# A change to a kernel

A Trainium2 kernel in raw Bass. Each change is traced through the code before it is run; then its result is given, and at the end why.

## The inputs

From the reference program:

~~~python
D_MODEL = 1024
BATCH = 1
SEQ = 512
DEPTH = 2
GRID_W = 64
CTX_LEN = 256
N_MIXERS = 2
N_FNET_LAYERS = (DEPTH + 1) // 2
N_RWKV_LAYERS = DEPTH // 2
N_VRES_LAYERS = N_RWKV_LAYERS - 1
FNET_GROUPS = 4
FNET_GROUP_DIM = D_MODEL // FNET_GROUPS
HEAD_SIZE = 64
N_HEADS = D_MODEL // HEAD_SIZE
D_DECAY_LORA = 64
D_AAA_LORA = 64
D_MV_LORA = 32
D_GATE_LORA = 128
N_DIRS = 2
N_EXPERTS = 16
D_EXPERT = 1024
CAPACITY_FACTOR = 2
NORM_EPS = 1e-6
LNX_EPS = 64e-5
HEAD_DIM = 64
N_GROUP_HEADS = 4
GROUP_WIDTH = N_GROUP_HEADS * HEAD_DIM
MIX_WIDTH = 4 * GROUP_WIDTH
MLA_Q_RANK = 256
MLA_KV_RANK = 128
MLA_NOPE = 64
MLA_ROPE = 32
MLA_V = 64
SWA_KV_HEADS = 2
SWA_WINDOW = 128
IDX_HEADS = 8
IDX_DIM = 32
DSA_TOPK = 256
FOX_HEADS = 4
D_FF = 4 * D_MODEL
ROPE_THETA = 10000.0
Q_BLOCK = 128
EPS = 1e-6
IN_WIDTH = sum(IN_SPLITS)
_drawn_inputs = setup_inputs
def setup_inputs(seed=0):
    out = dict(first_inputs(seed))
    for name, value in second_inputs(seed + 1).items():
        if name != "x":
            out[name + "_2"] = value
    return out
def setup_inputs(seed=0):
    import zlib
    import numpy as np
    out = dict(_drawn_inputs(seed))
    spreads = {}
    factors = {'ada_b': 3.033,
     'fnet_bo': 7.535,
     'rw_w1': 3.38,
     'rw_w2': 3.361,
     'rw_lnx_b': 8.0,
     'mla_q_norm_2': 8.0,
     'mla_kv_norm_2': 5.794,
     'swa_sinks_2': 8.0,
     'fox_b_f_2': 3.88}
    for name, (base, spread) in spreads.items():
        noise = np.random.default_rng([zlib.crc32(name.encode()), seed]).standard_normal(out[name].shape)
        drawn = base * np.exp(spread * noise) if base else spread * noise
        out[name] = __import__('jax').numpy.asarray(drawn.astype(out[name].dtype))
    for name, factor in factors.items():
        out[name] = (out[name] * factor).astype(out[name].dtype)
    return out
~~~

## The kernel

This version passes the check below. Parts that the changes do not touch are left out, as marked.

~~~python
import concourse.bass as bass
from concourse import mybir
from contextlib import ExitStack, contextmanager
import itertools
import math
import numpy as np
D = 1024
KT = D // 128
NX, NC = 512, 256
NE = 16
CAPX, CAPC = 2 * NX // NE, 2 * NC // NE
FILL = CAPX + CAPC
# ... lines 13 to 20 left out
HEADS = 4
# ... lines 22 to 27 left out
for _name, _w in [("c", 16), ("ada_b", 96), ("norm_g", 32), ("fnet_bo", 8), ("final_g", 8), ("mix", 48),
                  ("rwp", 81), ("router", 256), ("layer2", 54), ("final2", 8)]:
    VEC[_name] = (_n, _n + _w)
# ... lines 31 to 34 left out
for _name, _w in [("ident", 128), ("ones", 128), ("headones", 128), ("iota_row", CAPX), ("rows", 6),
                  ("chunk", 780), ("level", 12 * CH), ("strict", 2 * CH), ("incl", 2 * CH),
                   ("eye2", CH)]:
    TAB1[_name] = (_n, _n + _w)
# ... lines 39 to 42 left out
for _name, _w in [("cos64", 512), ("sin64", 512), ("cos32", 512), ("sin32", 512), ("rot64", 128), ("rot32", 128),
                  ("causal", 512), ("hide", 256), ("hidden", 512), ("upto", 512)]:
    TAB2[_name] = (_n, _n + _w)
# ... lines 46 to 49 left out
for _name, _w in [("C", 2 * 129), ("S", 2 * 128), ("cx", 2 * 257), ("cc", 129), ("sx", 2 * 255), ("sc", 127), ("alt", 386), ("w128", 1024)]:
    FN[_name] = (_n, _n + _w)
    _n += _w
assert _n <= 4096
PER = {
    "expert_ctx": dict(slab=12, fed=1),
    "expert": dict(slab=6, more=6, fed=1),
# ... lines 57 to 62 left out
for _d in range(2):
    _a = 1 - _d
    _zs = iter([("z", _a, _j) for _j in range(1, NCH)])
# ... lines 66 to 68 left out
    RK_PE += [("L", _d, _l, _g) for _l in range(LOOPED) for _g in range(2)]
# ... lines 70 to 75 left out
    _zs = iter([("z", _a, _j) for _j in range(1, NCH - 1)])
# ... lines 77 to 85 left out
    LV_DVE += [("T", _d, 0, _b) for _b in range(3)] + [("T", _d, _l, _g) for _l in range(1, LEVELS + 1) for _g in range(2)]
    LV_ACT += [("mv", _d, 2)] + [("HT", _d, _l, _g) for _l in range(1, LEVELS) for _g in range(2)]
    LV_POOL += [("ni", _d, _b) for _b in range(3)]
# ... lines 89 to 92 left out
for _name in RK_PE:
    _k, _rest = _name[0], _name[1:]
    if _k == "pre":
        RK_READ[_name] = {(1, 0)[_rest[1]]: [("act", (("pw", "pwc")[_rest[1]], _rest[0]))],
                          (5, 2)[_rest[1]]: [("act", (("pa", "pac")[_rest[1]], _rest[0]))]}
    elif _k == "z":
        RK_READ[_name] = {6: [("dve", _name)]} if _rest[1] < 11 else {}
        if _rest[1] == GC:
            RK_READ[_name][7] = [("dve", ("yf", _rest[0]))]
    elif _k == "kv":
        RK_READ[_name] = {(3, 0, 3)[_rest[1]]: [("dve", ("bc",) + _rest)]}
        if _rest[1]:
            RK_READ[_name][(None, 2, 4)[_rest[1]]] = [("dve", ("y",) + _rest)]
    elif _k in ("bc", "y"):
        RK_READ[_name] = {}
    elif _k == "sb":
        RK_READ[_name] = {_b: [("act", ("nt",) + _rest), ("act", ("ba",) + _rest)] for _b in (4, 5)}
    elif _k == "sk":
        RK_READ[_name] = {_b: [("dve", ("kt",) + _rest)] for _b in (0, 1)}
    elif _k == "L":
        _d, _l, _g = _rest
        RK_READ[_name] = {4 * _g + _b: [("lvd", ("T", _d, _l + 1, _g))] if _b < 2 else [("lva", ("HT", _d, _l + 1, _g))] for _b in range(4)}
    elif _k == "HT":
        RK_READ[_name] = {(2, 0)[_rest[2]] + _b: [("lvd", ("T", _rest[0], LEVELS, _rest[2]))] for _b in range(2)}
    else:
        _by = {"mean": ("dve", ("cen",)), "gate": ("dve", ("res",)), "x0": ("lvd", ("T", _rest[0], 0, _rest[-1]) if _k == "x0" else ())}
        _by.update({"mv": ("lva", _name)} if _rest[-1:] == (2,) else {})
        _by.update({_q: ("dve", _name) for _q in ("ar", "bonus")})
        RK_READ[_name] = {RK_BANK[_k][_rest[-1] if _rest else 0]: [_by.get(_k, ("act", _name))]}
RK_FREE, _last = {}, {}
for _before in (1, 0):
    for _name in RK_PE:
        RK_FREE[_name] = {_b: [(_e, _s, _was - _before) for _e, _s in _steps] for _b in RK_READ[_name] if _b in _last
                          for _was, _steps in [_last[_b]]}
        for _b, _steps in RK_READ[_name].items():
            _last[_b] = (_before, _steps)
def rk_count(order, p, name):
    return p * len(order) + (len(order) + place_in(order, name))
def lv_count(order, p, name):
    return p * len(order) + place_in(order, name) + LV_FIRST * (order is LV_ACT)
VARIANTS = ("mla", "swa", "fox", "dsa")
ATTENTION = [(_v, _i) for _v in VARIANTS for _i in range(NX // 128)]
AT_PE, AT_DVE, AT_ACT = [], [], []
def _index(i, half):
    return [("ix", i, h) for h in range(4 * half, 4 * half + 4)]
AT_PE += [("vtb", 0), ("vtb", 1), ("x", "cqi0"), ("x", "cqi1"), ("rot", "cqi0"), ("x", "cki"), ("rot", "cqi1"), ("x", "acq0"),
          ("rot", "cki"), ("x", "acq1")] + _index(1, 0) + [("x", "ackv")] + _index(1, 1) + [("x", "akr"), ("ss", 0), ("ss", 1)]
AT_PE += _index(2, 0) + [("x", "bk")] + _index(2, 1) + [("rot", "akr"), ("x", "bq0"), ("rot", "bk")] + _index(3, 0)
# ... lines 141 to 152 stand in the diff
AT_DVE += [("r", "qr0"), ("r", "qr1"), ("r", "bq1"), ("keep", 1), ("keep", 2), ("u", "cq0"), ("u", "cq1"), ("r", "cq0")]
AT_DVE += [("u", "ck0"), ("r", "cq1"), ("u", "ck1"), ("r", "ck0"), ("r", "ck1"), ("keep", 3)] + [("red", 0, _h) for _h in range(HEADS)]
for _u in range(len(ATTENTION)):
    _more = _u + 1 < len(ATTENTION)
    AT_PE += [("T", _u, 0), ("T", _u, 1)] + [("L", _u + 1, 0), ("L", _u + 1, 1)] * _more
    AT_PE += [("T", _u, 2), ("T", _u, 3)] + [("L", _u + 1, 2), ("L", _u + 1, 3)] * _more + [("R", _u), ("A", _u)]
    AT_ACT += [("pt", _u, _h) for _h in range(HEADS)] + [("exp", _u + 1, 0), ("exp", _u + 1, 1)] * _more + [("rb", _u)]
    AT_ACT += [("exp", _u + 1, 2), ("exp", _u + 1, 3)] * _more
    AT_DVE += [("rs", _u)] + [("red", _u + 1, _h) for _h in range(HEADS)] * _more + [("ev", _u)]
TURNED = ["cqi0", "cqi1", "cki", "akr", "bk", "bq0", "qr0", "qr1", "bq1", "cq0", "cq1", "ck0", "ck1"]
AT_BANK, AT_FREE = {}, {}
# ... lines 164 to 170 stand in the diff
    if _name in (("uq", 2), ("uq", 3)):
        _by = ("dve", "u", TURNED[4 + _name[1]])
# ... lines 173 to 178 stand in the diff
    def __init__(self, order):
        self.order, self.last = order, 0
    def next(self, *name):
        at = place_in(self.order, name)
        n, self.last = at - self.last, at
        assert n > 0, name
        return n
    def one(self, *name):
        n = self.next(*name)
        assert n == 1, name
        return n
    def rest(self):
        n, self.last = len(self.order) - self.last, 0
        return n
class Tally:
    def __init__(self):
        self.n = 0
        self.loops = []
    def at(self, more=0):
        v = self.n + more
        for i, per in self.loops:
            v = i * per + v
        return v
EX_PE = {
    True: ["xs0", "xs1", "xsc", "putx", "putc", "g0", "u0", "g1", "T0", "u1", "T1", "d0", "d1",
           "sx0", "sx1", "sx2", "sx3", "sc0", "sx4", "sx5", "sx6", "sx7", "sc1"],
    False: ["xs0", "xs1", "putx", "g0", "u0", "g1", "T0", "u1", "T1", "d0", "d1"] + [f"sx{_f}" for _f in range(8)],
# ... lines 206 to 234 left out
class Side:
    def __init__(self, eng, K):
        self.eng, self.K = eng, K
        self.t = {k: Tally() for k in ("slab", "filled", "fed", "asked", "answered", "nd", "na", "np", "more")}
        self.bank, self.width = 0, 8
# ... lines 240 to 247 left out
        self.bank = 0
# ... lines 249 to 256 left out
    def source(self):
        return "more" if self.doubled and (self.t["slab"].n + self.t["more"].n) % (2 * RING) >= RING else "slab"
    def slot(self):
        name = self.source()
        return self.t[name].n % RING + (RING if name == "more" else 0)
# ... lines 262 to 272 left out
    def loop(self, name, turns):
        first = {k: t.n for k, t in self.t.items()}
        with self.eng.Fori(0, turns) as i:
            for k, t in self.t.items():
                t.loops.append((i, PER.get(name, {}).get(k, 0)))
            yield i
            for k, t in self.t.items():
                t.loops.pop()
                got = t.n - first[k]
                if got and got != PER.get(name, {}).get(k, 0):
                    self.K.wrong.add((name, k, got))
                if got:
                    t.n = first[k] + PER.get(name, {}).get(k, 0) * turns
def build(nc, slabs_d, vecs_d, tabs1_d, tabs2_d, aux_d, lora_d, x_d, ctx_d, out_d, kv_d):
    f32 = mybir.dt.float32
    ALU = mybir.AluOpType
    ACT = mybir.ActivationFunctionType
    AX = mybir.AxisListType.X
    stack = ExitStack()
    with stack:
        def sb(name, shape):
            return stack.enter_context(nc.sbuf_tensor(name, shape, f32))
        def sem(name):
            return stack.enter_context(nc.semaphore(name))
        ring = [sb(f"ring{s}", [128, KT, HALF]) for s in range(RING)]
        resx, resc = sb("resx", [128, KT, NX]), sb("resc", [128, KT, NC])
        hx, hc = sb("hx", [128, KT, NX]), sb("hc", [128, KT, NC])
        vecs, tabs1 = sb("vecs_sb", [128, NVEC]), sb("tabs1_sb", [128, NTAB1])
        mod = sb("mod", [128, 2, 6, KT, 2])
        mods = mod[:, :, :, :, :].rearrange("p l j k c -> p (l j k) c")
        cell = sb("cell", [1, 1])[:, :]
        tiny = sb("tiny", [128, 1])[:, :]
# ... lines 305 to 310 stand in the diff
        kv_staged, kv_stored, k_loaded, v_loaded, g_loaded = (sem(n) for n in ("kv_staged", "kv_stored", "k_loaded", "v_loaded", "g_loaded"))
        ex_filled, ex_drained, ex_drained_act = (sem(n) for n in ("ex_filled", "ex_drained", "ex_drained_act"))
        norm_dve, norm_act, norm_pe, norm_pool = (sem(n) for n in ("norm_dve", "norm_act", "norm_pe", "norm_pool"))
        final_squared, gain_squared, final_added, final_summed = (sem(n) for n in ("final_squared", "gain_squared", "final_added", "final_summed"))
        squares_added, early_added = sem("squares_added"), sem("early_added")
        late_summed, late_copied, late_turned, late_placed, late_ready = (sem(n) for n in ("late_summed", "late_copied", "late_turned", "late_placed", "late_ready"))
        mix_filled, mix_drained = sem("mix_filled"), sem("mix_drained")
        ff_pe, ff_act, ff_drained, ff_made, ff_pool, ff_turned = (sem(n) for n in ("ff_pe", "ff_act", "ff_drained", "ff_made", "ff_pool", "ff_turned"))
        tok_filled, tok_drained, rows_stored = (sem(n) for n in ("tok_filled", "tok_drained", "rows_stored"))
        scattered, rows_back, act_steps = (sem(n) for n in ("scattered", "rows_back", "act_steps"))
        index_summed, index_ready, gathered, pool_steps = (sem(n) for n in ("index_summed", "index_ready", "gathered", "pool_steps"))
        slab_used, filled, drained, fed, mix_used = (sem(n) for n in ("slab_used", "filled", "drained", "fed", "mix_used"))
        asked, answered, tables_loaded, aux_loaded, stored = (sem(n) for n in ("asked", "answered", "tables_loaded", "aux_loaded", "stored"))
        class K:
            wrong = set()
            banks = P
        def vec(name):
            return vecs[:, VEC[name][0]:VEC[name][1]]
        def tab(name):
            return tabs1[:, TAB1[name][0]:TAB1[name][1]]
        def cut(whole, at, *shape):
            n = math.prod(shape)
            v = whole[:, at:at + n]
            if len(shape) == 2:
                v = v.rearrange("p (a b) -> p a b", a=shape[0])
            if len(shape) == 3:
                v = v.rearrange("p (a b c) -> p a b c", a=shape[0], b=shape[1])
            return v
# ... lines 339 to 500 left out
        S, o = cut(work, o, HEADS, NX), o + HEADS * NX
        PT, o = cut(work, o, HEADS, NX), o + HEADS * NX
# ... lines 503 to 540 left out
        cumk = rcf.rearrange("p (h n) -> p h n", h=HEADS)
        o = 1536
        aux = hcf[:, 0:o]
        pv, o = cut(hcf, o, 27), o + 32
        lf, o = cut(hcf, o, 4, HEADS), o + 16
        le, o = cut(hcf, o, 4, HEADS), o + 16
        sink, o = cut(hcf, o, HEADS), o + HEADS
        small, t8 = cut(hcf, o, 2), cut(hcf, o + 8, 8)
        o += 16
        lows, sums, esink = ([cut(hcf, o + at + HEADS * j, HEADS) for j in range(2)] for at in (0, 8, 16))
        rstd2, final_inv, final_root = (PT[:, j, :] for j in range(3))
        OT = hx
        VARIANTS_OUT = ("mla", "swa", "dsa", "fox")
        def span(v, i):
            return (128 * max(0, i - 1) if v == "swa" else 0), 128 * (i + 1)
        TURN = {"cqi0": (Fm, 10, 32, None), "cqi1": (Fm, 11, 32, None), "cki": (Fm, 17, 32, None), "akr": (Fm, 16, 32, None),
                "bk": (Fm, 5, 64, None), "bq0": (Fm, 3, 64, -64 ** -0.5), "bq1": (Fm, 4, 64, -64 ** -0.5),
                "qr0": (QR, 0, 32, -96 ** -0.5), "qr1": (QR, 1, 32, -96 ** -0.5), "cq0": (Fm, 6, 64, -64 ** -0.5),
                "cq1": (Fm, 7, 64, -64 ** -0.5), "ck0": (Fm, 8, 64, None), "ck1": (Fm, 9, 64, None)}
        PLAIN = {"acq0": 0, "acq1": 1, "ackv": 2, "dq0": 12, "dq1": 13, "dk0": 14, "dk1": 15}
        def rows_of(h):
            return slice(64 * (h % 2), 64 * (h % 2) + 64)
        def factors(v, h):
            return {"mla": [(QN[:, h // 2, :], KN[:, h // 2, :]), (QR[:, h // 2, :], Fm[:, 16, :])],
                    "swa": [(Fm[:, 3 + h // 2, :], Fm[:, 5, :])], "dsa": [(Fm[:, 6 + h // 2, :], Fm[:, 8 + h // 2, :])],
                    "fox": [(Fm[:, 12 + h // 2, :], Fm[:, 14 + h // 2, :])]}[v]
        def values(v, h):
            return {"mla": (VA, 64 * h), "swa": (VT, 64 * (h % 2)), "dsa": (VT, 128 + 64 * h), "fox": (VT, 384 + 64 * h)}[v]
        def at_done(engine, l, *name):
# ... lines 570 to 576 stand in the diff
            per = {c: len(order[c]) if isinstance(order, dict) else len(order) for c in (True, False)}
            names = order[l == 0] if isinstance(order, dict) else order
            return i * per[l == 0] + (first + (NE // 2 * per[True] if l else 0) + place_in(names, name))
        def ex_pe(l, i, name):
            return ex_count(EX_PE, l, i, name)
        def ex_dve(l, i, name):
            return ex_count(EX_DVE, l, i, name, len(EX_DVE[True]))
        def ex_act(l, i, name):
            return ex_count(EX_ACT, l, i, name)
        def ex_bank(l, name):
            return P[EX_BANK[l == 0][name][0]]
        MIX = {"w": 1, "a": 4, "g": 5, "k": 2, "v": 3, "r": 0}
        LORA = [(0, NC, NX, "w"), (1, 0, NC, "w"), (2, NC, NX, "a"), (3, 0, NC, "a"), (4, NC, NX, "g")]
        WIDE = [(what, half) for what in "kvr" for half in range(2)]
        def wide(what, half):
            if what == "r":
                return [(((2, 3, 0, 1), (6, 7, 2, 3))[half][m4], m4, NC, NX) for m4 in range(4)]
            return [(2 * m4 + q, m4, at, n) for m4 in range(4) for q, (at, n) in enumerate(((NC, NX), (0, NC)))]
        DECAY = -math.exp(-0.5)
        CHUNKED = "p (c n) -> p c n"
        def rk_done(engine, p, *name):
            order = {"pe": RK_PE, "dve": RK_DVE, "act": RK_ACT, "pool": RK_POOL}[engine]
            return {"pe": rk_pe, "dve": rk_dve, "act": rk_act, "pool": rk_pool}[engine], rk_count(order, p, name)
        def lv_done(engine, p, *name):
            order = {"lvd": LV_DVE, "lva": LV_ACT, "lvp": LV_POOL}[engine]
            return {"lvd": lv_dve, "lva": lv_act, "lvp": lv_pool}[engine], lv_count(order, p, name)
        def rk_bank(*name):
# ... lines 604 to 608 left out
        def score_banks(name):
            b = {"sb": 4, "sk": 0}[name]
            return PB[:, b:b + 2, :].rearrange("p x n -> p (x n)")
        def factor_copies(name, kind):
            b, at = {"sb": 4, "sk": 0}[name], {"key": 128, "a": 384}[kind]
            return PB[:, b:b + 2, at:at + 128].rearrange("p x (c n) -> p x c n", c=2)
        PAIRED = "p (q i) n -> p q i n"
        def level_banks(kind, g):
            b = {"H": (0, 4), "HT": (2, 6), "last": (2, 0)}[kind][g]
            return PB[:, b:b + 2, 0:3 * CH].rearrange("p x (i n) -> p x i n", i=3)
# ... lines 619 to 711 left out
        def _(pe):
# ... lines 713 to 876 left out
            def moe(l, ctx):
# ... lines 878 to 948 left out
                def experts(i, by_dma=False):
# ... lines 950 to 984 left out
                    def turned(h):
                        bx = bank(f"T{h}x")
                        for q in range(4):
                            m = pe.transpose(bx[:, q * 128:(q + 1) * 128], hidx[:, q * 128:(q + 1) * 128], ident)
                        if ctx:
                            bcx = bank(f"T{h}c")
# ... lines 991 to 1124 left out
            def banks(p, *name, after=()):
# ... lines 1126 to 1128 left out
                for engine in ("dve", "act", "pool"):
                    order = {"dve": RK_DVE, "act": RK_ACT, "pool": RK_POOL}[engine]
                    last = max(((-step[1], place_in(order, step[2:])) for step in list(after) + freed if step[0] == engine), default=None)
                    if last:
                        pe.wait_ge(*rk_done(engine, p + last[0], *order[last[1] - 1]))
                for engine, order in (("lvd", LV_DVE), ("lva", LV_ACT), ("lvp", LV_POOL)):
                    last = max(((-step[1], place_in(order, step[2:])) for step in list(after) + freed if step[0] == engine), default=None)
# ... lines 1136 to 1141 left out
            def turned_inverse(p, d, b):
                out, = banks(p, "x0", d, b, after=[("lvp", 0, "ni", d, b)])
                other, = banks(p, "mv", d, b, after=[("act", 1, "vt", 1), ("dve", 1 - d, "mt", d, b)])
# ... lines 1145 to 1165 left out
            def key_sums(p, h):
                at, n = ((0, NC), (NC, NX))[h]
                out, = banks(p, "kn", h, after=[("act", 0, "kq"), *[("act", 0, "pac", 0)] * (p < 0)])
# ... lines 1169 to 1171 left out
            def head_sums(p, name, x, engine, step):
                out, = banks(p, name, after=[(engine, 0) + step])
                mm(out[:, :], headones, x, 0, 1).then_inc(rk_pe, rk.next(name))
            def gate_product(p):
                pe.wait_ge(g_loaded, p * 16 + 16)
                out, = banks(p, "gate", after=[("act", 0, "var")])
# ... lines 1178 to 1182 left out
            def looped_levels(p, d):
                ts, hs = lv_count(LV_DVE, p, ("T", d, 0, 0)), lv_count(LV_ACT, p, ("HT", d, 1, 0))
                banks(p, "L", d, 0, 0)
# ... lines 1186 to 1192 left out
                for l in range(LOOPED):
                    for g in range(2):
                        rk.one("L", d, l, g)
            def last_level(p, d, g):
                banks(p, "HT", d, LOOPED, g, after=[("lvd", 0, "T", d, LOOPED, g), ("lva", 0, "HT", d, LOOPED, g)])
                level_products(level_banks("last", g), TL, NT[d], g).then_inc(rk_pe, rk.one("HT", d, LOOPED, g))
            def chain(p, d, j):
                c = CHAIN[d][j]
                out = banks(p, "z", d, j, after=[("dve", d, "zi", d) if j == 1 else ("dve", 0, "z", d, j - 1)]
# ... lines 1202 to 1207 left out
            def scores(p, d, b, between=None):
                banks(p, "sb", d, b, after=[("pool", 0, "dec", d, b), ("dve", 0, "ara", d)])
# ... lines 1210 to 1232 left out
            def inverse_times(p, d, b):
                out, = banks(p, "wu", d, b, after=[("lvd", 0, "T", d, LEVELS, int(b > 0)), ("lva" if b == 2 else "act", 0, "mv", d, b)])
# ... lines 1235 to 1242 left out
            def chunk_products(p, d, b, beside=None):
                out, = banks(p, "ar", d, b, after=[("act", 0, "wu", d, b)] + [("pool", 0, "qm", d, b)] * (b > 0))
# ... lines 1245 to 1363 left out
            kept_warm(P[0], 1)
            gate_product(KT)
            kept_warm(P[0], 1)
            pe.wait_ge(*rk_done("dve", KT, "res"))
            me.first_bank()
            me.width = 7
            dense_summed([(Rx[:, 1:KT + 1, :], NX)], [(sqx3, P[7], NX)], 2)
            me.width = 8
            moe(1, False)
            for n, k in enumerate((0, 2, 4, 6, 7)):
                if k < 6:
                    pe.wait_ge(final_added, n + 1)
                else:
                    pe.wait_ge(final_squared, k + 1)
                m = mm(P[0][:, :], ones, sq2[:, k, :], n, 5)
            m.then_inc(norm_pe, me.add("np"))
            for n, k in enumerate((0, 2, 4, 6)):
                pe.wait_ge(final_added, n + 4)
                m = mm(P[7][:, :], ones, sq_gain[:, k, :], n, 4)
            m.then_inc(final_summed, 1)
            kept_warm(P[1], 2)
            me.t["np"].n += 1
            me.t["na"].n += 2 * KT + 1
            me.t["nd"].n += 2 * KT
            def at_ready(l, *name, after=()):
                for engine, order in (("dve", AT_DVE), ("act", AT_ACT)):
                    last = max((place_in(order, step[1:]) for step in list(after) + AT_FREE.get(name, []) if step[0] == engine), default=0)
# ... lines 1391 to 1397 stand in the diff
            with me.loop("layer", 2) as l:
                ak = Steps(AT_PE)
                def product(name, w, c0):
                    out = at_ready(l, "x", name)
                    for k in range(KT):
                        m = mm(out[:, :], w[:, k, c0:c0 + 128], hx[:, k, :], k, KT)
                    m.then_inc(at_pe, ak.one("x", name))
                def by_token(out, w, c0, n, tt):
                    for k in range(KT):
                        m = mm(out, hx[:, k, tt * 128:(tt + 1) * 128], w[:, k, c0:c0 + n], k, KT)
                    return m
                def rotated(name):
                    out = at_ready(l, "rot", name, after=[("dve", "u", name)])
                    mm(out[:, :], tab2(f"rot{TURN[name][2]}"), sines[TURNED.index(name) % 3], 0, 1).then_inc(at_pe, ak.one("rot", name))
                def index_scores(i, half):
                    n = 128 * (i + 1)
                    for h in range(4 * half, 4 * half + 4):
                        out = at_ready(l, "ix", i, h, after=[("dve", "r", "cki")])
                        rows = slice(32 * (h % 4), 32 * (h % 4) + 32)
                        mm(out[:, 0:n], Fm[rows, 10 + h // 4, 128 * i:128 * i + 128], Fm[rows, 17, 0:n], 0, 1).then_inc(at_pe, ak.one("ix", i, h))
                def low_rank(j):
                    out = at_ready(l, "uq", j, after=[("dve", "nrm")])
                    if j < 4:
                        for k in range(2):
                            m = mm(out[:, :], uq[:, k, j * 128:(j + 1) * 128], Fm[:, k, :], k, 2)
                    else:
                        m = mm(out[:, :], ukv[:, (j - 4) * 128:(j - 3) * 128], Fm[:, 2, :], 0, 1)
                    m.then_inc(at_pe, ak.one("uq", j))
                def forgets(h):
                    out = at_ready(l, "fg", h, after=[("dve", "lf", 2)])
# ... lines 1428 to 1430 left out
                def logits(u, pair):
                    v, i = ATTENTION[u]
                    k0, k1 = span(v, i)
                    n = k1 - k0
                    outs = [at_ready(l, "L", u, h) for h in pair]
                    parts = len(factors(v, 0))
                    for part in range(parts):
                        for out, h in zip(outs, pair):
                            q, key = factors(v, h)[part]
                            m = pe.matmul(out[:, 0:n], q[rows_of(h), 128 * i:128 * i + 128], key[rows_of(h), k0:k1], start=(part == 0), stop=(part == parts - 1 and v != "fox"))
                            if part == parts - 1 and v != "fox":
                                m.then_inc(at_pe, ak.one("L", u, h))
                    if v == "fox":
                        for out, h in zip(outs, pair):
                            pe.matmul(out[:, n - 128:n], ident, tab2("hidden")[:, 384:512], start=False, stop=True).then_inc(at_pe, ak.one("L", u, h))
                def turned(u, h):
                    v, i = ATTENTION[u]
                    k0, k1 = span(v, i)
                    out = at_ready(l, "T", u, h, after=[("act", "exp", u, h)])
                    for a in range(0, k1 - k0, 128):
                        m = pe.transpose(out[:, a:a + 128], S[:, h, a:a + 128], ident)
                    m.then_inc(at_pe, ak.one("T", u, h))
                def times_values(u, pair):
# ... lines 1454 to 1456 left out
                    out = at_ready(l, "A", u, after=[("act", "pt", u, h) for h in pair])
# ... lines 1458 to 1464 left out
                def roots_spread(u):
                    out = at_ready(l, "R", u, after=[("dve", "rs", u)])
                    for h in range(HEADS):
                        m = mm(head_place(out, h), sums[u % 2][:, h:h + 1].to_broadcast([128, 64]), ident, 0, 1)
                    m.then_inc(at_pe, ak.one("R", u))
# ... lines 1470 to 1476 left out
                for j in range(2):
                    out = at_ready(l, "vtb", j)
# ... lines 1479 to 1496 left out
                product("akr", w, 0)
                for j, tiles in enumerate(((0, 1), (2,))):
                    out = at_ready(l, "ss", j, after=[("act", "x", "ackv")])
# ... lines 1500 to 1505 left out
                rotated("akr")
# ... lines 1507 to 1510 left out
                uq = aux[:, 0:1024].rearrange("p (k n) -> p k n", k=2)
# ... lines 1512 to 1514 left out
                for j in range(2):
                    out = at_ready(l, "va", j)
# ... lines 1517 to 1520 left out
                product("bq1", w, 384)
                pe.drain().then_inc(slab_used, 1)
                index_scores(3, 1)
                rotated("qr0")
                w = at_slab()
                for tt in range(4):
                    out = at_ready(l, "vta", tt)
                    by_token(out[:, :], w, 0, 512, tt).then_inc(at_pe, ak.one("vta", tt))
                    if tt == 0:
                        rotated("qr1")
                        rotated("bq1")
                    elif tt == 1:
                        forgets(0)
                        forgets(1)
                    elif tt == 2:
                        forgets(2)
                        forgets(3)
                pe.drain().then_inc(slab_used, 1)
                w = at_slab()
                product("cq0", w, 0)
                product("cq1", w, 128)
                rotated("cq0")
                product("ck0", w, 256)
                rotated("cq1")
                product("ck1", w, 384)
                pe.drain().then_inc(slab_used, 1)
                rotated("ck0")
                w = at_slab()
# ... lines 1549 to 1562 stand in the diff
                        logits(u + 1, (0, 1))
                    turned(u, 2)
                    turned(u, 3)
                    if more:
                        logits(u + 1, (2, 3))
                    roots_spread(u)
                    times_values(u, (0, 1))
                    times_values(u, (2, 3)).then_inc(at_pe, ak.one("A", u))
                assert ak.rest() == 0
                pe.wait_ge(*at_done("dve", l, "ev", len(ATTENTION) - 1))
                me.first_bank()
                me.width = 7
                dense_summed([(OT, NX)], [(sq2, P[7], NX)], l * 2 + 3)
                me.width = 8
                me.t["na"].n += 1
                me.t["nd"].n += 2 * KT
                pe.wait_ge(drained, me.first_bank())
                def block_of(n, a, sums, b, ready=None, turned=None, made=None, last=True):
                    def term(name, left, right, each=None):
                        count = left.shape[1]
                        for k in range(count):
                            if each:
                                each(k)
                            m = mm(ff_result(n, name), left[:, k, :], right[:, k, :], k, count)
                            if name == "p3" and k == 0 and last:
                                m.then_inc(slab_used, 1)
                        return m
                    def summed(step):
                        pe.wait_ge(ff_pool, l * (4 * FF) + (4 * n + step))
                        if turned:
                            pe.wait_ge(ff_turned, l * 4 + step)
                    if n >= 2:
                        pe.wait_ge(ff_drained, l * FF + (n - 1))
                    term("p1", a["a11"], b["b11"], ready and ready(0))
                    term("p2", a["a12"], b["b21"], ready and ready(1))
                    summed(1)
                    if made is not None:
# ... lines 1600 to 1634 left out
        def _(act):
# ... lines 1636 to 1684 left out
            def moe(l, ctx):
# ... lines 1686 to 1707 left out
                def experts(i, by_dma=False):
# ... lines 1709 to 1714 left out
                    def turned(h):
                        act.wait_ge(ex_filled, ex_pe(l, i, f"T{h}"))
                        if ctx:
# ... lines 1718 to 1724 left out
                            act.activation(hidTc[:, 4 * h:4 * h + 4, :].rearrange("p (a c) n -> p c a n", a=2),
                                           ex_bank(l, f"T{h}c")[:, 0:256].rearrange("p (c a n) -> p c a n", c=2, a=2), ACT.Copy)
                        act.activation(hidTx[:, 4 * h:4 * h + 4, :], ex_bank(l, f"T{h}x")[:, :].rearrange("p (q n) -> p q n", q=4),
# ... lines 1728 to 1765 left out
            def copied(p, dst, src, *name, scale=1.0):
                act.wait_ge(*rk_done("pe", p, *({"nt": "sb", "ba": "sb"}.get(name[0], name[0]),) + name[1:]))
# ... lines 1768 to 1834 left out
            def level_copies(p, d, l):
                for g in range(2):
                    act.wait_ge(*rk_done("pe", p, "L", d, l - 1, g))
# ... lines 1838 to 1946 left out
            with me.loop("layer", 2) as l:
# ... lines 1948 to 1951 left out
                ak = Steps(AT_ACT)
# ... lines 1953 to 1970 left out
                def exponentials(u, pair):
                    v, i = ATTENTION[u]
                    n = span(v, i)[1] - span(v, i)[0]
                    for h in pair:
                        low = lows[u % 2][:, h:h + 1]
                        act.wait_ge(*at_done("dve", l, "red", u, h))
                        if v == "swa":
                            act.activation(esink[u % 2][:, h:h + 1], pv[:, 19 + h:20 + h], ACT.Exp, bias=low)
                        act.activation(S[:, h, 0:n], at_bank("L", u, h)[:, 0:n], ACT.Exp, bias=low, scale=-1.0, accum_out=sums[u % 2][:, h:h + 1])
                        act.drain().then_inc(at_act, ak.one("exp", u, h))
                def weights_back(u, h):
# ... lines 1982 to 1984 left out
                    act.wait_ge(*at_done("pe", l, "T", u, h))
                    act.activation(copied_to, at_bank("T", u, h)[:, 0:n], ACT.Copy).then_inc(at_act, ak.one("pt", u, h))
                def roots_back(u):
                    act.wait_ge(*at_done("pe", l, "R", u))
                    if u > 0:
                        act.wait_ge(*at_done("dve", l, "ev", u - 1))
                    act.activation(spread, at_bank("R", u)[:, 0:256], ACT.Copy).then_inc(at_act, ak.one("rb", u))
# ... lines 1992 to 1996 left out
                act.wait_ge(*at_done("dve", l, "lf", 1))
                act.activation(le, le, ACT.Ln).then_inc(at_act, ak.one("lfl"))
                squared("acq1")
                relu_of(1, 0)
                squared("ackv")
                relu_of(1, 1)
                act.wait_ge(*at_done("pe", l, "ss", 1))
                act.activation(S[:, 0, :], at_bank("ss", 0)[:, :], ACT.Ln, bias=small[:, 0:1], scale=1.0 / 256)
                act.activation(S[:, 1, :], at_bank("ss", 1)[:, :], ACT.Ln, bias=small[:, 0:1], scale=1.0 / 128)
                act.drain()
                act.activation(S[:, 0:2, :], S[:, 0:2, :], ACT.Exp, scale=-0.5).then_inc(at_act, ak.one("root"))
                relu_of(2, 0)
                relu_of(2, 1)
                relu_of(3, 0)
                for j in range(2):
                    copied(QN[:, j, :], at_bank("uq", j)[:, :], "uq", j, scale=-96 ** -0.5)
                for j in range(2):
                    copied(KN[:, j, :], at_bank("uq", 4 + j)[:, :], "uq", 4 + j)
                for j in range(2):
                    token_rows(VA, "va", j, 256)
                relu_of(3, 1)
                for tt in range(2):
                    copied(VT[:, tt, 0:512], at_bank("vta", tt)[:, :], "vta", tt)
                copied(cumk[:, 0, :], at_bank("fg", 0)[:, :], "fg", 0)
                copied(cumk[:, 1, :], at_bank("fg", 1)[:, :], "fg", 1)
                copied(VT[:, 2, 0:512], at_bank("vta", 2)[:, :], "vta", 2)
                copied(cumk[:, 2, :], at_bank("fg", 2)[:, :], "fg", 2)
# ... lines 2024 to 2031 stand in the diff
                        weights_back(u, h)
                    if more:
                        exponentials(u + 1, (0, 1))
                    roots_back(u)
                    if more:
                        exponentials(u + 1, (2, 3))
                assert ak.rest() == 0
                tile_squares([(resx, sq2)])
                root(rstd3, [(P[7], NX)])
                me.t["nd"].n += KT
                for n in range(FF):
                    if n > FF - 4:
                        for k in (2 * (n - FF + 3), 2 * (n - FF + 3) + 1):
                            tile_square(k, [(resx, hx)])
                    act.wait_ge(ff_pe, l * FF + (n + 1))
                    if n:
                        act.wait_ge(ff_drained, l * FF + n)
                    act.activation(keep1, ff_result(n, "p1"), ACT.Copy).then_inc(ff_act, 1)
                    act.activation(keep4, ff_result(n, "p4"), ACT.Copy).then_inc(ff_act, 1)
                for k in (KT - 2, KT - 1):
                    tile_square(k, [(resx, hx)])
            root(rstd2, [(P[7], NX)])
            for k in range(KT):
                act.wait_ge(norm_dve, me.next("nd"))
                act.dma_start(out_d[128 * k:128 * k + 128, :], hx[:, k, :]).then_inc(stored, 16)
            act.wait_ge(stored, 16 * KT)
        @block.vector
        def _(v):
            me = Side(v, K)
            t = me.t
            def pass_on():
                v.memset(cell, 0.0)
            def tt(out, a, b, op):
                v.tensor_tensor(out, a, b, op)
            def ts(out, a, s1, op0, s2=None, op1=None):
                if op1 is None:
# ... lines 2068 to 2368 left out
            def step_of(p, d, l, g):
                v.wait_ge(*rk_done("pe", p, "L", d, l - 1, g))
# ... lines 2371 to 2588 left out
            with me.loop("layer", 2) as l:
# ... lines 2590 to 2599 left out
                def joined(name):
                    dst, j, d, scale = TURN[name]
                    v.wait_ge(*at_done("pe", l, "rot", name))
                    v.tensor_tensor(dst[:, j, :], dst[:, j, :], at_bank("rot", name)[:, :], ALU.add).then_inc(at_dve, ak.one("r", name))
# ... lines 2604 to 2621 left out
                def lowest(u, h):
# ... lines 2623 to 2625 left out
                    v.wait_ge(*at_done("pe", l, "L", u, h))
# ... lines 2627 to 2635 left out
                    bank = at_bank("L", u, h)[:, 0:n]
# ... lines 2637 to 2642 left out
                def roots_of(u):
                    v.wait_ge(*at_done("act", l, "exp", u, HEADS - 1))
# ... lines 2645 to 2648 left out
                def rows_out(u):
                    va, i = ATTENTION[u]
                    j = 2 * VARIANTS_OUT.index(va)
                    v.wait_ge(*at_done("pe", l, "A", u))
                    v.wait_ge(*at_done("act", l, "rb", u))
                    v.tensor_tensor(OT[:, j:j + 2, 128 * i:128 * i + 128], at_bank("A", u)[:, 0:256].rearrange("p (a n) -> p a n", a=2),
# ... lines 2655 to 2681 left out
                taken("akr", ("x", "akr"))
# ... lines 2683 to 2686 left out
                joined("akr")
# ... lines 2688 to 2694 left out
                taken("qr0", ("uq", 2))
                taken("qr1", ("uq", 3))
# ... lines 2697 to 2702 left out
                joined("qr1")
# ... lines 2704 to 2717 left out
                taken("ck1", ("x", "ck1"))
                joined("ck0")
                rounds(3, 3)
                joined("ck1")
                rounds(3, 3)
                hidden(3)
                for h in range(HEADS):
                    lowest(0, h)
                for u in range(len(ATTENTION)):
                    roots_of(u)
                    for h in range(HEADS):
# ... lines 2729 to 2978 left out
def shape_tables():
# ... lines 2980 to 3001 left out
    for d in (64, 32):
# ... lines 3003 to 3006 left out
        rot = np.zeros((128, 128))
        for r in range(128):
            if r % d < half:
                rot[r + half, r] = -1.0
            else:
                rot[r - half, r] = 1.0
        t2[f"rot{d}"] = rot
# ... lines 3014 to 3031 left out
    for name, T, at in (("x", 512, 0), ("c", 256, 257)):
        half = T // 2
        r = 1.0 / math.sqrt(T * 256)
        weight = np.where(np.arange(half) == 0, r, 2 * r)[:, None]
        put("c" + name, np.cos(angles(np.arange(half), np.arange(half + 1), T)) * weight, half + 1)
        put("s" + name, -np.sin(angles(np.arange(1, half), np.arange(1, half), T)) * 2 * r, half - 1)
        first[int(name == "c"), FN["alt"][0] + at:FN["alt"][0] + at + half + 1] = r * (-1.0) ** np.arange(half + 1)
    return pack(t1, TAB1), pack(t2, TAB2), first.astype(f)
def lay_out(i):
# ... lines 3041 to 3091 left out
    (acq, ackv, akr, bq, bk, bv, cq, ck, cv, cqi, cki, cw, dq, dk, dv, df) = cols
    swap = np.concatenate([np.arange(64 * h, 64 * h + 64) for h in (0, 2, 1, 3)])
    order = np.concatenate([dv[128:], cw, df, cqi, np.zeros(116, int), np.tile(cki, 4), acq, ackv, np.tile(akr, 4), bk, bq[swap],
# ... lines 3095 to 3117 left out
    def tiles(v):
        return v.reshape(-1, 128).T
# ... lines 3120 to 3134 left out
    return {"slabs": slabs, "vecs": vecs, "tabs1": tabs1, "tabs2": tabs2, "aux": aux, "lora": lora,
            "xT": np.ascontiguousarray(g["x"][0].T), "ctxT": np.ascontiguousarray(g["ctx"][0].T)}
def kernel(**inputs):
# ... lines 3138 to 3148 left out
    return _np.ascontiguousarray(r.results[0]["outT"].T)[None]
~~~

## The check

Each version is built for the chip and then run in the instruction-level simulator with its race detector on. The run must end, and the outputs must be finite and agree with the reference within bounds. A version can fail by a data race, a semaphore race, a deadlock, NaN or inf, wrong values, a read of memory that it has not written, or a refusal by the build. The simulator fills memory that was never written with NaN and refuses most reads of bytes that still belong to an earlier tile.

## Change 1, to the kernel above

~~~diff
--- before.py
+++ after.py
@@ -141,12 +141,11 @@
 AT_PE += [("uq", _j) for _j in range(6)] + [("va", 0), ("va", 1), ("rot", "bq0"), ("x", "bq1")] + _index(3, 1) + [("rot", "qr0")]
 AT_PE += [("vta", 0), ("rot", "qr1"), ("rot", "bq1"), ("vta", 1), ("fg", 0), ("fg", 1), ("vta", 2), ("fg", 2), ("fg", 3), ("vta", 3)]
 AT_PE += [("x", "cq0"), ("x", "cq1"), ("rot", "cq0"), ("x", "ck0"), ("rot", "cq1"), ("x", "ck1"), ("rot", "ck0"), ("x", "dq0"),
-          ("rot", "ck1"), ("x", "dq1"), ("x", "dk0"), ("x", "dk1")]
-AT_PE += [("L", 0, _h) for _h in range(HEADS)]
+          ("rot", "ck1"), ("x", "dq1")] + [("L", 0, _h) for _h in range(HEADS)] + [("x", "dk0"), ("x", "dk1")]
 AT_ACT += [("vtb", 0), ("vtb", 1), ("lfe",), ("x", "acq0"), ("lfl",), ("x", "acq1")] + _index(1, 0) + [("x", "ackv")] + _index(1, 1)
 AT_ACT += [("root",)] + _index(2, 0) + _index(2, 1) + _index(3, 0) + [("uq", 0), ("uq", 1), ("uq", 4), ("uq", 5), ("va", 0), ("va", 1)]
 AT_ACT += _index(3, 1) + [("vta", 0), ("vta", 1), ("fg", 0), ("fg", 1), ("vta", 2), ("fg", 2), ("fg", 3), ("vta", 3)]
-AT_ACT += [("x", "dq0"), ("x", "dq1"), ("x", "dk0"), ("x", "dk1")] + [("exp", 0, _h) for _h in range(HEADS)]
+AT_ACT += [("x", "dq0"), ("x", "dq1")] + [("exp", 0, _h) for _h in range(HEADS)] + [("x", "dk0"), ("x", "dk1")]
 AT_DVE += [("u", "cqi0"), ("u", "cqi1"), ("lf", 0), ("r", "cqi0"), ("u", "cki"), ("r", "cqi1"), ("lf", 1), ("r", "cki"), ("lf", 2)]
 AT_DVE += _index(1, 0) + _index(1, 1) + [("u", "akr")] + _index(2, 0) + [("u", "bk")] + _index(2, 1) + [("r", "akr"), ("nrm",)]
 AT_DVE += [("u", "bq0"), ("r", "bk")] + _index(3, 0) + [("u", "qr0"), ("u", "qr1"), ("r", "bq0"), ("u", "bq1")] + _index(3, 1)
@@ -164,7 +163,7 @@
 _read = {}
 for _j, _name in enumerate(AT_PE):
     _k = _name[0]
-    _b = {"L": _name[-1], "T": 4 + _name[-1] % 2 if _k == "T" else 0, "A": 6, "R": 7}.get(_k, _j % 8)
+    _b = {"L": _name[-1], "T": (4, 5, 7)[(HEADS * _name[1] + _name[-1]) % 3] if _k == "T" else 0, "A": 6, "R": 8}.get(_k, _j % 8)
     _by = {"L": ("act", "exp"), "T": ("act", "pt"), "A": ("dve", "ev"), "R": ("act", "rb"), "rot": ("dve", "r")}.get(_k, ("act", _k)) + _name[1:]
     if _k == "x" and _name[1] in TURNED:
         _by = ("dve", "u") + _name[1:]
@@ -173,6 +172,8 @@
     if _k == "ss":
         _by = ("act", "root")
     AT_BANK[_name] = _b
+    if _name == ("R", 0):
+        _read[8] = _read[6]
     AT_FREE[_name] = [_read[_b]] if _b in _read else []
     _read[_b] = _by
 class Steps:
@@ -305,6 +306,7 @@
         work = sb("work", [128, WORK])
         PB = stack.enter_context(nc.psum_tensor("bank", [128, 8, 512], f32))
         P = [PB[:, i, :] for i in range(8)]
+        AT_PLACE = P + [PB[:, 6, 256:512]]
         slab_loaded = [sem(f"slab_loaded{s}") for s in range(2 * RING)]
         at_pe, at_dve, at_act, pe_steps, dve_steps = (sem(n) for n in ("at_pe", "at_dve", "at_act", "pe_steps", "dve_steps"))
         rk_pe, rk_dve, rk_act, rk_pool = (sem(n) for n in ("rk_pe", "rk_dve", "rk_act", "rk_pool"))
@@ -570,7 +572,7 @@
             order, count = {"pe": (AT_PE, at_pe), "dve": (AT_DVE, at_dve), "act": (AT_ACT, at_act)}[engine]
             return count, l * len(order) + place_in(order, name)
         def at_bank(*name):
-            return P[AT_BANK[name]]
+            return AT_PLACE[AT_BANK[name]]
         CHAIN = [tuple(range(NCH)), (3, 2, 1, 0) + tuple(range(NCH - 1, 3, -1))]
         BATCHES = [slice(GC * b, GC * b + GC) for b in range(3)]
         def ex_count(order, l, i, name, first=0):
@@ -1391,7 +1393,7 @@
                     if last:
                         pe.wait_ge(*at_done(engine, l, *order[last - 1]))
                 pe.sem_inc(pe_steps)
-                return P[AT_BANK[name]] if name in AT_BANK else None
+                return AT_PLACE[AT_BANK[name]] if name in AT_BANK else None
             def at_slab():
                 pe.wait_ge(slab_loaded[me.slot()], me.landed())
                 return me.next_slab()
@@ -1549,14 +1551,16 @@
                 product("dq0", w, 0)
                 rotated("ck1")
                 product("dq1", w, 128)
+                at_ready(l, after=[("act", "uq", 5), ("dve", "r", "qr1"), ("dve", "r", "akr")])
+                logits(0, (0, 1))
+                logits(0, (2, 3))
                 product("dk0", w, 256)
                 product("dk1", w, 384)
                 pe.drain().then_inc(slab_used, 1)
-                at_ready(l, after=[("act", "x", "dk1"), ("dve", "r", "ck1")])
-                logits(0, (0, 1))
-                logits(0, (2, 3))
                 for u in range(len(ATTENTION)):
                     more = u + 1 < len(ATTENTION)
+                    if u == 3:
+                        at_ready(l, after=[("act", "x", "dk1"), ("dve", "r", "ck1")])
                     turned(u, 0)
                     turned(u, 1)
                     if more:
@@ -2024,8 +2028,9 @@
                 copied(cumk[:, 3, :], at_bank("fg", 3)[:, :], "fg", 3)
                 copied(VT[:, 3, 0:512], at_bank("vta", 3)[:, :], "vta", 3)
                 for name, scale in (("dq0", -64 ** -0.5), ("dq1", -64 ** -0.5), ("dk0", 1.0), ("dk1", 1.0)):
+                    if name == "dk0":
+                        exponentials(0, range(HEADS))
                     copied(Fm[:, PLAIN[name], :], at_bank("x", name)[:, :], "x", name, scale=scale)
-                exponentials(0, range(HEADS))
                 for u in range(len(ATTENTION)):
                     more = u + 1 < len(ATTENTION)
                     for h in range(HEADS):
~~~

### Trace

1. Hunks in order.
 - AT_PE: ("L",0,0..3) moves in front of ("x","dk0"), ("x","dk1").
 - AT_ACT: ("exp",0,0..3) moves in front of the dk0 and dk1 copies.
 - Bank rule: T goes from banks 4, 5 to a rotation over 4, 5, 7; R goes from bank 7 to index 8.
 - `_read[8] = _read[6]` is set when ("R", 0) is met.
 - `AT_PLACE = P + [PB[:, 6, 256:512]]`: index 8 is the upper half of bank 6.
 - `at_bank` and `at_ready` index AT_PLACE.
 - PE stream: logits(0) precede dk0 and dk1, with a smaller wait; the old wait moves to u == 3.
 - ACT stream: `exponentials(0, range(HEADS))` runs before the dk0 copy.

2. Do the orders still match the streams? The Steps class needs increments in list order. PE emits dq1, L(0,0..3), dk0, dk1; for mla, L is incremented at part 1 in the order 0, 1, then 2, 3. ACT emits dq0, dq1, exp 0..3, dk0, dk1. Both match, so no `assert n > 0` or `n == 1` fires on the printed lines.

3. Banks by hand. Counting AT_PE from 0: x cq0 is 63, x cq1 64, rot cq0 65, x ck0 66, rot cq1 67, x ck1 68, rot ck0 69, x dq0 70, rot ck1 71, x dq1 72, L 73 to 76, dk0 77, dk1 78.
 Modulo 8: rot cq0 is bank 1, ck0 2, rot cq1 3, ck1 4, rot ck0 5, dq0 6, rot ck1 7, dq1 0, dk0 5, dk1 6.
 L(0,0) waits for the dq1 copy, L(0,1) for r cq0, L(0,2) for u ck0, L(0,3) for r cq1. dk0 waits for r ck0, dk1 for the dq0 copy. Each wait names the real last reader.

4. The T rotation: T(0,0) is bank 4 (freed by u ck1), T(0,1) bank 5 (dk0 copy), T(0,2) bank 7 (r ck1), T(0,3) bank 4 again (pt(0,0)). T(1,0) is index 4 % 3 = 1, bank 5, freed by pt(0,1). The last, T(15,3), is 63 % 3 = 0, bank 4. The previous reader is always in `_read`, so the rotation closes. P[7] used by the later `dense_summed` follows the wait on ev(15), which follows A(15) and hence every pt.

5. Are the operands of early L(0) ready? mla reads QN, KN, QR and Fm[:,16]. The new wait names act uq 5, dve r qr1 and dve r akr. AT_ACT has uq 0, 1, 4, 5 in order, so QN and KN are covered. r qr1 follows r qr0 and r akr in AT_DVE, so QR and Fm 16 are covered. Both engines are strict FIFO by the Trainium skill's TensorE page, and the semaphore counts are attached to completions or drains.

6. Can the moved dk copies be read too early? dk0 and dk1 are Fm 14 and 15, read only by fox, units 8 to 11. At u == 3 PE waits for act x dk1 and dve r ck1 before logits(4). swa, units 4 to 7, reads Fm 3 to 5, covered by r ck1. Units 1 to 3 are mla again. No gap.

7. Does a wait cycle appear? exp(0,h) waits for red(0,h), which waits for L(0,h). L(0) needs only dq1's copy, u ck0 and r cq1, none of which need dk. The dk0 copy waits for PE dk0, which waits for r ck0, ahead of red in AT_DVE. T(0,1) waits for the dk0 copy, which follows exp(0,3). pt(0,0) waits for T(0,0), issued earlier. No cycle closes.

8. hx is still read by products dk0 and dk1 after L(0), and OT = hx is written by ev(0). ev(0) waits for A(0), later than dk1 on PE, and the skill says matmuls complete in program order. S is written by exp(0) only after red(0,h), at the same DVE place as before, after keep 3. Closed.

9. Shapes: R gets a [128, 256] view. `at_bank("R", u)[:, 0:256]` fits exactly. `head_place` is left out, but the copy reads only 256 columns. A is read as `[:, 0:256]`, so the bytes of A and R are disjoint. `first_mm` of either clears bits over all of bank 6 on the quadrants it writes, but each group is finished before the other starts there: R(u), A(u), R(u+1) run in PE order and the skill says data are not cleared. Values stay sound on this account.

10. Now bank 6 is shared by two readers and PE. First trip, R(0): `_read[8] = _read[6]` gives act x dk1, the last bank-6 reader. A(0) also waits for act x dk1. Good.
 R(u+1) against ev(u): AT_DVE has rs u, red u+1, ev u, then rs u+1. `roots_spread` waits for rs u+1, so ev(u) has finished reading bank 6. Closed.
 rb(u+1) against ev(u): `act.wait_ge(*at_done("dve", l, "ev", u - 1))` orders ACT after that DVE read. Closed.

11. A(u) against rb(u): is PE's write of A(u) into bank 6 ordered with ACT's read of R(u) from the same bank? PE issues `roots_spread(u)`, then `times_values(u, (0, 1))` and `(2, 3)`. A waits through `after=[("act", "pt", u, h) for h in pair]` and AT_FREE, which is ev(u-1), as A's `_read[6]` never holds rb. In AT_ACT, pt(u,0..3) precede exp(u+1,0), exp(u+1,1), then rb(u). So the largest ACT count A(u) awaits is pt(u,3), short of rb(u).
 In the other direction, `roots_back` waits for PE R(u) and ev(u-1), not for A(u). With u = 7: R(7) increments, PE starts A(7) once pt(7,3) is counted, and ACT may reach rb(7) while A(7) streams into columns 0:256. With u = 15 there is no exp between: rb(15) directly follows pt(15,3), the very step A(15) awaits, so overlap is likeliest there.

12. Is that a fault despite disjoint columns? The Trainium skill's PSUM page says a TensorE write and a ScalarE read on one bank and 32-partition quadrant at once raise `PSUM_COLLISION`, also at disjoint columns, and that guarding must go by bank × quadrant. R and A both cover all 128 partitions. Before the change R was in bank 7 and A in 6, so the pair had no shared bank. Lines 1454 to 1464 of `times_values` are partly left out; the printed at_ready carries no rb wait.

13. Weighing: orders, operands, T banks and values close. The one unordered pair is PE's A(u) write and ACT's rb(u) read in bank 6, present for every u and likeliest to overlap at u = 15. It touches no common byte, so a detector that looked only at bytes would let it through; the check counts a bank conflict as a race. The forecast is a data race through a PSUM bank conflict, with real doubt on that point.

Verdict before the run: it fails with a data race (chance of passing: 40 in 100).

### Result

The version failed with a data race.

~~~text
PsumBankConflict: PSUM bank conflict (core 0): Activation READ(bank) and the earlier PE WRITE(bank) both use PSUM bank 6, partitions 0-31, and nothing orders them: the earlier instruction is PE instruction #15106 and engine Activation is only synchronized with PE instructions through #15103.
Prior Instruction I-12675 :  PE Matmult out=[dt.float32@bank_set+3200:[[4096, 64], [1, 128]]] in=[dt.float32@work_set+23088:[[25344, 128], [1, 128]], dt.float32@work_set+19120:[[25344, 128], [1, 64]]] start_tensor_calc=True stop_tensor_calc=True tile_size=(128, 64) tile_position=(0, 0) 
Current Instruction I-17561 : ACT Activation wait:S[at_pe]>=R[Activation_tmp_17558] out=[dt.float32@tabs1_sb_set+1606:[[2322, 128], [1, 256]]] in=[dt.float32@bank_set+3328:[[4096, 128], [1, 256]], 0, 1, 0] func=ActivationFunctionType.Copy  update:S[at_act]++1
~~~

## Trying a fix

Steps 11 and 12 found it: ACT's `rb` read at `bank_set+3328` (bank 6, column 256) is synchronized with PE only through #15103, while A's Matmult #15106 writes column 128. A must wait for `rb`; its `at_ready` call supplies that for every unit and keeps the bank layout.

~~~diff
--- before.py
+++ after.py
@@ -1457,5 +1457,5 @@
                     k0, k1 = span(v, i)
                     nk = (k1 - k0) // 128
-                    out = at_ready(l, "A", u, after=[("act", "pt", u, h) for h in pair])
+                    out = at_ready(l, "A", u, after=[("act", "pt", u, h) for h in pair] + [("act", "rb", u)])
                     for kk in range(nk):
                         for h in pair:
~~~

PE now starts A(u) only after rb(u) has read bank 6. The new risk is a wait cycle: rb(u) follows exp(u+1,0) and exp(u+1,1), whose logits PE issues before R(u), and it needs ev(u-1), which needs only A(u-1). So none closes. R(u+1) follows ev(u) through rs(u+1). No increment is added, so every count stays. What remains is a hidden second fault in the left-out lines, which is unlikely. Chance of passing: 90 in 100.

The patched version passed the check.

The run confirms that the added wait cures the fault in the simulator (the patched version was not run on a chip). The `rb` wait holds both pairs of A(u), and gives up their overlap with exp(u+1,0) and exp(u+1,1), behind which rb(u) stands. The forecast's "which needs only A(u-1)" is false: `rows_out` also waits for rb(u-1), and ev(u-1) follows the reds of unit u in AT_DVE. No cycle arises from these.

## Why change 1 failed

The Trainium skill's PSUM page gives the deciding rule: order is owed by bank and 32-partition quadrant, though the bytes are disjoint. Before the change, R in bank 7 and A in bank 6 kept the two apart with no wait. By that page, accesses that overlap in time raise `PSUM_COLLISION` and colliding readers mostly get wrong data, so on a chip the fault could give wrong results too (not run).

The trace in hindsight. The trace's forecast was right. Step 11 decided it, with step 12 supplying the bank rule.

Step 7 is false in "L(0) needs only dq1's copy, u ck0 and r cq1": L(0,1) also waits for r cq0, as step 3 says, and the combined wait adds uq 5, r qr1 and r akr. All precede the reds or exps concerned, so its finding stands.

Step 11 is false in "PE starts A(7) once pt(7,3) is counted": by the printed `after=[("act", "pt", u, h) for h in pair]`, the pair (0, 1) waits only as far as pt(7,1), and only the pair (2, 3) waits for pt(7,3). Both counts fall short of rb(7), so its finding stands.

Steps 9, 11 and 12 leaned on left-out lines of `head_place` and `times_values`. The message settles their doubt: no rb wait is hidden there, and disjoint columns do not excuse a shared bank. The reported matmul has both start and stop set, so it is likely from a unit with one 128-wide key tile, not unit 15. In the patched version the wait holds for every unit.

To carry over. When two PSUM results are packed into column halves of one bank, check that any two accesses to that bank by different engines on a shared 32-partition quadrant are ordered one way or the other, two reads included. A wait table keyed by a made-up index such as 8 does not show such pairs.
